# A change to a kernel

A Trainium2 kernel in Tile for eight cores. Each change is traced through the code before it is run; then its result is given, and at the end why.

## The inputs

From the reference program:

~~~python
D_MODEL = 1024
BATCH = 1
SEQ = 2048
DEPTH = 1
CHUNK = 64
Q_BLOCK = 128
N_MIXERS = 3
D_FF = 4 * D_MODEL
EPS = 1e-6
A_HEADS = 8
A_HEAD_DIM = D_MODEL // (2 * A_HEADS)
A_V_DIM = 2 * A_HEAD_DIM
POOL_WINDOWS = (2, 4, 8, 16)
POOL_GROUP = D_MODEL // len(POOL_WINDOWS)
C_HEADS = 8
C_HEAD_DIM = D_MODEL // C_HEADS
C_KV_HEADS = 2
IDX_HEADS = 8
IDX_DIM = 64
TOPK_MAX = 256
C_SPLIT_SIZES = (C_HEADS * C_HEAD_DIM, C_KV_HEADS * C_HEAD_DIM, C_KV_HEADS * C_HEAD_DIM,
                 IDX_HEADS * IDX_DIM, IDX_DIM, IDX_HEADS)
C_IN = sum(C_SPLIT_SIZES)
kernel_name = "hybrid_diffattn_pool_dsa_trunk"
_drawn_inputs = setup_float32
def setup_float32(seed: int = 0) -> dict:
    key = jax.random.key(0)
    ks = jax.random.split(key, 24)
    f32 = jnp.float32
    nA, nB, nC = _n_layers_of(0), _n_layers_of(1), _n_layers_of(2)
    def w(k, shape, fan_in, gain=1.0):
        return jax.random.normal(k, shape, f32) * (gain * fan_in ** -0.5)
    def g(k, shape):
        return 1.0 + 0.02 * jax.random.normal(k, shape, f32)
    def lam(k, shape):
        return 0.1 * jax.random.normal(k, shape, f32)
    return {
        "x": jax.random.normal(ks[0], (BATCH, SEQ, D_MODEL), f32),
        "norm1_g": g(ks[1], (DEPTH, D_MODEL)),
        "norm2_g": g(ks[2], (DEPTH, D_MODEL)),
        "a_w_in": w(ks[3], (nA, D_MODEL, 3 * D_MODEL), D_MODEL),
        "a_q_norm_g": g(ks[4], (nA, A_HEAD_DIM)),
        "a_k_norm_g": g(ks[5], (nA, A_HEAD_DIM)),
        "a_lambda_q1": lam(ks[6], (nA, A_HEAD_DIM)),
        "a_lambda_k1": lam(ks[7], (nA, A_HEAD_DIM)),
        "a_lambda_q2": lam(ks[8], (nA, A_HEAD_DIM)),
        "a_lambda_k2": lam(ks[9], (nA, A_HEAD_DIM)),
        "a_subln_g": g(ks[10], (nA, A_V_DIM)),
        "a_w_out": w(ks[11], (nA, A_HEADS * A_V_DIM, D_MODEL), A_HEADS * A_V_DIM, 0.5),
        "b_w_group": w(ks[12], (nB, len(POOL_WINDOWS), POOL_GROUP, POOL_GROUP), POOL_GROUP),
        "b_scale": g(ks[13], (nB, D_MODEL)),
        "c_w_in": w(ks[14], (nC, D_MODEL, C_IN), D_MODEL),
        "c_q_norm_g": g(ks[15], (nC, C_HEAD_DIM)),
        "c_k_norm_g": g(ks[16], (nC, C_HEAD_DIM)),
        "c_w_out": w(ks[17], (nC, C_HEADS * C_HEAD_DIM, D_MODEL), C_HEADS * C_HEAD_DIM, 0.5),
        "mlp_w1": w(ks[18], (DEPTH, D_MODEL, D_FF), D_MODEL),
        "mlp_w2": w(ks[19], (DEPTH, D_FF, D_MODEL), D_FF, 0.5),
    }
def setup_float32(seed=0):
    import zlib
    import numpy as np
    out = dict(_drawn_inputs(seed))
    spreads = {}
    factors = {'norm1_g': 3.651,
     'norm2_g': 4.854,
     'a_q_norm_g': 7.743,
     'a_k_norm_g': 6.673,
     'a_lambda_q1': 5.427,
     'a_lambda_k2': 8.0,
     'a_subln_g': 6.43}
    for name, (base, spread) in spreads.items():
        noise = np.random.default_rng([zlib.crc32(name.encode()), seed]).standard_normal(out[name].shape)
        drawn = base * np.exp(spread * noise) if base else spread * noise
        out[name] = __import__('jax').numpy.asarray(drawn.astype(out[name].dtype))
    for name, factor in factors.items():
        out[name] = (out[name] * factor).astype(out[name].dtype)
    return out
def setup_inputs():
    return {k: jnp.asarray(v).astype(jnp.bfloat16) for k, v in setup_float32(0).items()}
~~~

## The kernel

This version passes the check below.

~~~python
from contextlib import ExitStack
import concourse.bass as bass
import concourse.tile as tile
from concourse import mybir
from concourse.kernels.custom_comms.mesh import (
    tile_mesh_allgather_device,
    tile_mesh_alltoall_device,
)
from concourse.masks import make_identity
F32 = mybir.dt.float32
BF = mybir.dt.bfloat16
FH = mybir.dt.float16
AF = mybir.ActivationFunctionType
OP = mybir.AluOpType
AX = mybir.AxisListType
GROUPS = [list(range(8))]
EPS = 1e-6
NEG = -1.0e30
OFFLOAD = {}
PBUFS = 24
def input_shard_spec():
    return {}
def kernel(tc, ins, outs):
    nc = tc.nc
    x = ins["x"][0]
    w_in = ins["a_w_in"][0].rearrange("(t p) f -> p t f", p=128)
    w_out = ins["a_w_out"][0].rearrange("(t p) f -> p t f", p=128)
    w1d = ins["mlp_w1"][0].rearrange("(t p) f -> p t f", p=128)
    w2d = ins["mlp_w2"][0].rearrange("(t p) f -> p t f", p=128)
    out = outs[0][0]
    es = ExitStack()
    pid = nc.scalar.partition_id()
    with es, tc.manual_schedule(engines={mybir.EngineType.Pool}):
        cp = es.enter_context(tc.sbuf_pool(name="const", bufs=1))
        wp = es.enter_context(tc.sbuf_pool(name="wts", bufs=1))
        qes = ExitStack()
        qp = qes.enter_context(tc.sbuf_pool(name="qkv", bufs=1))
        nc.scalar.preload_act_table_set("natural_log_exp_and_others")
        xT = qp.tile([128, 8, 2048], BF, name="xT")
        wqt = qp.tile([128, 4, 384], F32, name="raw", bufs=2)
        wq = wqt[:].rearrange("p a b -> p (a b)").bitcast(BF).rearrange("p (t f) -> p t f", f=384)
        ws = qp.tile([128, 8, 384], FH, name="ws")
        g1 = cp.tile([128, 8], BF, name="g1")
        xres = cp.tile([128, 2, 1024], BF, name="xres")
        nc.scalar.dma_start(
            out=xres[:, 0:1, :], in_=x.rearrange("(b q) f -> q b f", b=2)[bass.ds(pid * 128, 128), 0:1, :]
        )
        nc.scalar.dma_start(
            out=xres[:, 1:2, :], in_=x.rearrange("(b q) f -> q b f", b=2)[bass.ds(pid * 128, 128), 1:2, :]
        )
        for j in range(3):
            nc.scalar.dma_start(
                out=wq[:, :, j * 128 : (j + 1) * 128],
                in_=w_in[:, :, bass.ds(pid * 128 + j * 1024, 128)],
            )
        nc.sync.dma_start(out=g1[:], in_=ins["norm1_g"][0].rearrange("(t p) -> p t", p=128))
        mine = cp.tile([128, 2], F32, name="mine")
        allsq = cp.tile([128, 8, 2], F32, name="allsq")
        xsq = qp.tile([128, 2, 1024], BF, name="xsq")
        for p in range(2):
            nc.scalar.activation(
                out=xsq[:, p, :], in_=xres[:, p, :], func=AF.Square, accum_out=mine[:, p : p + 1]
            )
        with tc.collective(replica_groups=GROUPS, shared_outs=[allsq[:]], sems=2) as cc:
            recv_sem, sent_sem = cc.sems
            inc = cc.remote_dma_broadcast_einops(
                allsq[:], mine[:], remote_sem=recv_sem, local_sem=sent_sem, repeat="R p f -> S p R f"
            )
            cc.wait_inc(recv_sem, inc, acquire=[allsq[:]])
            cc.wait_inc(
                sent_sem, nc.gpsimd.remote_dma_broadcast_local_sem_inc, acquire_for_writing=[mine[:]],
                block_collective=True,
            )
        sent = nc.gpsimd.memset(mine[:], 0.0)
        def load_x(a, b):
            d = nc.sync.dma_start_transpose(out=xT[:, :, a:b], in_=x[a:b, :])
            after(sent, d)
            return d
        def after(first, then):
            tc.add_manual_dep(
                then.ins, first.ins.name,
                mybir.DependencyInfo(mybir.DependencyClass.Sync, mybir.DependencyReason.DATA),
                reason="loads in the order of their need",
            )
        load_x(0, 128)
        gq = cp.tile([128, 1], BF, name="gq")
        gk = cp.tile([128, 1], BF, name="gk")
        for half in range(2):
            sl = slice(half * 64, half * 64 + 64)
            nc.gpsimd.dma_start(out=gq[sl, :], in_=ins["a_q_norm_g"].rearrange("o p -> p o"))
            nc.gpsimd.dma_start(out=gk[sl, :], in_=ins["a_k_norm_g"].rearrange("o p -> p o"))
        load_x(128, 256)
        for c in range(1, 8):
            lastx = load_x(c * 256, c * 256 + 256)
        gs = cp.tile([128, 1], BF, name="gs")
        lq = cp.tile([128, 4, 64], BF, name="lq")
        g2 = cp.tile([128, 1024], BF, name="g2")
        nc.gpsimd.dma_start(out=gs[:], in_=ins["a_subln_g"].rearrange("o p -> p o"))
        for j, n in enumerate(("a_lambda_q1", "a_lambda_k1", "a_lambda_q2", "a_lambda_k2")):
            nc.gpsimd.dma_start(out=lq[:, j, :], in_=ins[n][0].partition_broadcast(128))
        def late_loads():
            after(lastx, nc.sync.dma_start(out=g2[:], in_=ins["norm2_g"][0].partition_broadcast(128)))
        ident = cp.tile([128, 128], BF, name="ident")
        make_identity(nc, ident[:])
        identh = cp.tile([128, 128], FH, name="identh")
        nc.vector.tensor_copy(out=identh[:], in_=ident[:])
        ones = cp.tile([128, 1], BF, name="ones")
        nc.vector.memset(ones[:], 1.0)
        maskL = cp.tile([128, 128], BF, name="maskL")
        maskR = cp.tile([128, 128], BF, name="maskR")
        sel = cp.tile([128, 128], BF, name="sel")
        nc.gpsimd.memset(maskL[:], 0.0)
        nc.gpsimd.memset(maskR[:], 0.0)
        nc.gpsimd.memset(sel[:], 0.0)
        for r in (0, 64):
            nc.gpsimd.memset(maskL[r : r + 1, 0:64], 1.0)
            nc.gpsimd.memset(maskR[r : r + 1, 64:128], NEG)
            nc.gpsimd.memset(sel[r : r + 1, :], 1.0)
        epsc = cp.tile([128, 1], F32, name="epsc")
        nc.vector.memset(epsc[:], EPS)
        gqk = cp.tile([128, 1], F32, name="gqk")
        nc.vector.tensor_tensor(out=gqk[:], in0=gq[:], in1=gk[:], op=OP.mult)
        nc.vector.tensor_scalar(out=gqk[:], in0=gqk[:], scalar1=0.125, scalar2=None, op0=OP.mult)
        g1f = cp.tile([128, 8], F32, name="g1f")
        nc.vector.tensor_copy(out=g1f[:], in_=g1[:])
        for t in range(8):
            if t % 8 < 5:
                nc.vector.tensor_scalar(
                    out=ws[:, t, :], in0=wq[:, t, :], scalar1=g1f[:, t : t + 1], scalar2=None, op0=OP.mult
                )
            else:
                nc.scalar.activation(out=ws[:, t, :], in_=wq[:, t, :], func=AF.Copy, scale=g1f[:, t : t + 1])
        gsub = cp.tile([128, 1], F32, name="gsub")
        lprod = cp.tile([128, 2, 64], F32, name="lprod")
        lsum = cp.tile([128, 2], F32, name="lsum")
        lexp = cp.tile([128, 2], F32, name="lexp")
        cvec = cp.tile([128, 2], F32, name="cvec")
        def lambdas():
            nc.vector.tensor_scalar(out=gsub[:], in0=gs[:], scalar1=0.8, scalar2=None, op0=OP.mult)
            lqv = lq[:].rearrange("p (a b) d -> p a b d", b=2)
            nc.vector.tensor_tensor(out=lprod[:], in0=lqv[:, :, 0, :], in1=lqv[:, :, 1, :], op=OP.mult)
            nc.vector.tensor_reduce(out=lsum[:], in_=lprod[:], op=OP.add, axis=AX.X)
            nc.scalar.activation(out=lexp[:], in_=lsum[:], func=AF.Exp)
            nc.vector.memset(cvec[:], 1.0)
            nc.vector.scalar_tensor_tensor(
                out=cvec[:, 1:2], in0=lexp[:, 1:2], scalar=-0.2, in1=lexp[:, 0:1],
                op0=OP.add, op1=OP.subtract,
            )
        aes = ExitStack()
        at = aes.enter_context(tc.sbuf_pool(name="attn1", bufs=1, side="right"))
        psM = es.enter_context(tc.psum_pool(name="psM", bufs=2))
        psS = es.enter_context(tc.psum_pool(name="psS", bufs=2))
        psA = es.enter_context(tc.psum_pool(name="psA", bufs=2))
        qT = at.tile([128, 2048], FH, name="qT")
        kT = at.tile([128, 2048], FH, name="kT")
        vx = at.tile([128, 16, 132], BF, name="vx")
        nc.gpsimd.memset(vx[:, :, 128:129], 1.0)
        raws, ssqs = {}, {}
        rst = cp.tile([128, 4, 16], F32, name="rst")
        def rowstats():
            nc.vector.tensor_scalar(
                out=rst[:, 0, :].rearrange("p (b r) -> p b r", b=2), in0=allsq[:].rearrange("p r b -> p b r"),
                scalar1=1.0 / 1024, scalar2=EPS, op0=OP.mult, op1=OP.add,
            )
            nc.vector.tensor_scalar(out=rst[:, 1, :], in0=rst[:, 0, :], scalar1=EPS, scalar2=None, op0=OP.mult)
            nc.scalar.activation(out=rst[:, 2, :], in_=rst[:, 0, :], func=AF.Ln)
            nc.scalar.activation(out=rst[:, 3, :], in_=rst[:, 2, :], func=AF.Exp, scale=-0.5)
        def project(c):
            raw = raws[c] = qp.tile([128, 4, 384], F32, name="raw", bufs=2)
            ssq = ssqs[c] = qp.tile([128, 4, 4], F32, name="ssq", bufs=2)
            for t in range(4):
                i = c * 4 + t
                ps = psA.tile([128, 512], F32, name="acc")
                for d in range(8):
                    nc.tensor.matmul(
                        ps[:, 0:384], lhsT=xT[:, d, i * 128 : (i + 1) * 128], rhs=ws[:, d, :],
                        start=d == 0, stop=d == 7,
                    )
                nc.scalar.copy(out=raw[:, t, :], in_=ps[:, 0:384])
                sq = qp.tile([128, 256], BF, name="sq", bufs=2)
                nc.scalar.activation(out=sq[:], in_=ps[:, 0:256], func=AF.Square)
                nc.vector.tensor_reduce(
                    out=ssq[:, t, :], in_=sq[:].rearrange("p (a b) -> p a b", b=64), op=OP.add, axis=AX.X
                )
                yield
        def normalize(c):
            raw, ssq = raws[c], ssqs[c]
            st = qp.tile([128, 3, 16], F32, name="st", bufs=2)
            nc.vector.scalar_tensor_tensor(
                out=st[:, 0, :].rearrange("p (a b) -> p a b", b=4), in0=ssq[:], scalar=1.0 / 64,
                in1=rst[:, 1, c * 4 : c * 4 + 4].unsqueeze(2).broadcast_to([128, 4, 4]), op0=OP.mult, op1=OP.add,
            )
            nc.scalar.activation(out=st[:, 1, :], in_=st[:, 0, :], func=AF.Ln)
            nc.scalar.activation(out=st[:, 2, :], in_=st[:, 1, :], func=AF.Exp, scale=-0.5)
            yield
            pq = psA.tile([128, 2, 512], FH, name="acc")
            for t in range(4):
                i = c * 4 + t
                qk = qp.tile([128, 4, 64], FH, name="qk", bufs=2)
                nc.vector.tensor_tensor(
                    out=qk[:], in0=raw[:, t, 0:256].rearrange("p (a b) -> p a b", b=64),
                    in1=st[:, 2, t * 4 : t * 4 + 4].unsqueeze(2).broadcast_to([128, 4, 64]), op=OP.mult,
                )
                qkf = qk[:].rearrange("p a b -> p (a b)")
                nc.tensor.transpose(pq[:, 0, t * 128 : (t + 1) * 128], qkf[:, 0:128], identh[:])
                nc.tensor.transpose(pq[:, 1, t * 128 : (t + 1) * 128], qkf[:, 128:256], identh[:])
            nc.scalar.activation(
                out=qT[:, c * 512 : (c + 1) * 512], in_=pq[:, 0, :], func=AF.Copy, scale=gqk[:]
            )
            nc.scalar.copy(out=kT[:, c * 512 : (c + 1) * 512], in_=pq[:, 1, :])
            for t in range(4):
                nc.gpsimd.tensor_scalar(
                    out=vx[:, c * 4 + t, 0:128], in0=raw[:, t, 256:384], scalar1=rst[:, 3, c * 4 + t : c * 4 + t + 1], scalar2=None,
                    op0=OP.mult,
                )
            yield
        stages = [at.tile([128, 8, 128], BF, name=f"stage{p}") for p in range(2)]
        recv = [cp.tile([128, 8, 128], BF, name=f"recv{p}") for p in range(2)]
        P = {}
        mT = {}
        nqs = [at.tile([128, 4, 128], BF, name=f"nq{b}") for b in range(2)]
        for b in range(2):
            nc.gpsimd.memset(nqs[b][:], 0.0)
        def maxes(g):
            nq = nqs[g % 2]
            for t in range(4):
                i = 4 * g + t
                W = (i + 1) * 128
                nch = (W + 511) // 512
                cm = at.tile([128, 2, 4], F32, name="cm", bufs=2)
                nof = OFFLOAD.get(g, 0)
                if nof:
                    sb = at.tile([128, 2, 2, 512], BF, name="sb", bufs=2)
                for c in range(nch):
                    w = min(512, W - c * 512)
                    ps = [psM.tile([128, 512], F32, name="mx") for m in range(2)]
                    for m in range(2):
                        r = slice(m * 64, m * 64 + 64)
                        nc.tensor.matmul(
                            ps[m][:, 0:w], lhsT=qT[r, i * 128 : (i + 1) * 128], rhs=kT[r, c * 512 : c * 512 + w],
                            start=True, stop=True, skip_group_check=True,
                        )
                    if c == nch - 1:
                        for m in range(2):
                            r = slice(m * 64, m * 64 + 64)
                            nc.tensor.matmul(
                                ps[m][:, w - 128 : w], lhsT=maskL[r, :], rhs=maskR[r, :], start=False, stop=True,
                                skip_group_check=True,
                            )
                    if c < nof:
                        for m in range(2):
                            nc.scalar.copy(out=sb[:, c, m, :], in_=ps[m][:])
                        if c == nof - 1:
                            for k in range(1, nof):
                                nc.vector.tensor_tensor(out=sb[:, 0], in0=sb[:, 0], in1=sb[:, k], op=OP.max)
                            for h in (256, 128):
                                nc.vector.tensor_tensor(
                                    out=sb[:, 0, :, 0:h], in0=sb[:, 0, :, 0:h], in1=sb[:, 0, :, h : 2 * h], op=OP.max
                                )
                    else:
                        for m in range(2):
                            nc.vector.tensor_reduce(
                                out=cm[:, m, c : c + 1], in_=ps[m][:, 0:w], op=OP.max, axis=AX.X
                            )
                    yield
                if nof:
                    nc.vector.tensor_reduce(out=cm[:, :, nof - 1], in_=sb[:, 0, :, 0:128], op=OP.max, axis=AX.X)
                nqv = nq[:, t, :].rearrange("p (a b) -> p a b", b=64)[:, :, 0]
                nc.vector.tensor_reduce(out=nqv, in_=cm[:, :, max(0, nof - 1) : nch], op=OP.max, axis=AX.X, negate=True)
            pm = psA.tile([128, 4, 128], BF, name="acc")
            for t in range(4):
                nc.tensor.transpose(pm[:, t, :], nq[:, t, :], ident[:])
            mT[g] = at.tile([128, 4, 128], BF, name="mT", bufs=2)
            nc.scalar.copy(out=mT[g][:], in_=pm[:])
            yield
        def scores(g):
            mr = mT[g][:].rearrange("p a b -> p (a b)")
            for j in range(4 * g + 4):
                off = max(0, j - 4 * g) * 128
                ps = psS.tile([128, 2, 512], F32, name="s")
                for m in range(2):
                    r = slice(m * 64, m * 64 + 64)
                    nc.tensor.matmul(
                        ps[:, m, off:512], lhsT=kT[r, j * 128 : (j + 1) * 128],
                        rhs=qT[r, g * 512 + off : (g + 1) * 512],
                        start=True, stop=False, skip_group_check=True,
                    )
                for m in range(2):
                    r = slice(m * 64, m * 64 + 64)
                    nc.tensor.matmul(
                        ps[:, m, off:512], lhsT=sel[r, :], rhs=mr[r, off:512],
                        start=False, stop=True, skip_group_check=True,
                    )
                if j >= 4 * g:
                    for m in range(2):
                        r = slice(m * 64, m * 64 + 64)
                        nc.tensor.matmul(
                            ps[:, m, off : off + 128], lhsT=maskR[r, :], rhs=maskL[r, :],
                            start=False, stop=True, skip_group_check=True,
                        )
                pt = at.tile([128, 2, 512], BF, name="P", bufs=PBUFS)
                nc.scalar.activation(out=pt[:, :, off:512], in_=ps[:, :, off:512], func=AF.Exp)
                P[g, j] = pt
                yield
        def values(g):
            o = at.tile([128, 4, 128], F32, name="o", bufs=2)
            for t in range(4):
                i = 4 * g + t
                po = psA.tile([128, 512], F32, name="acc")
                for m in range(2):
                    for j in range(i + 1):
                        nc.tensor.matmul(
                            po[:, m * 132 : m * 132 + 129], lhsT=P[g, j][:, m, t * 128 : (t + 1) * 128],
                            rhs=vx[:, j, 0:129], start=j == 0, stop=j == i,
                        )
                    if m == 0:
                        yield
                pv = po[:, 0:264].rearrange("p (a b) -> p a b", b=132)
                rl = at.tile([128, 2], F32, name="rl", bufs=2)
                nc.vector.reciprocal(out=rl[:], in_=pv[:, :, 128])
                o1 = at.tile([128, 128], F32, name="o1", bufs=2)
                nc.vector.tensor_scalar(
                    out=o1[:], in0=pv[:, 1, 0:128], scalar1=rl[:, 1:2], scalar2=cvec[:, 1:2],
                    op0=OP.mult, op1=OP.mult,
                )
                nc.vector.scalar_tensor_tensor(
                    out=o[:, t, :], in0=pv[:, 0, 0:128], scalar=rl[:, 0:1], in1=o1[:], op0=OP.mult, op1=OP.add
                )
                yield
            osq = at.tile([128, 4, 128], F32, name="osq", bufs=1)
            nc.gpsimd.tensor_tensor(out=osq[:], in0=o[:], in1=o[:], op=OP.mult)
            ost = at.tile([128, 3, 4], F32, name="ost", bufs=2)
            nc.vector.tensor_reduce(out=ost[:, 0, :], in_=osq[:], op=OP.add, axis=AX.X)
            nc.scalar.activation(out=ost[:, 1, :], in_=ost[:, 0, :], func=AF.Ln, scale=1.0 / 128, bias=epsc[:])
            nc.scalar.activation(out=ost[:, 2, :], in_=ost[:, 1, :], func=AF.Exp, scale=-0.5)
            on = at.tile([128, 4, 128], BF, name="on", bufs=2)
            nc.gpsimd.tensor_tensor(
                out=on[:], in0=o[:], in1=ost[:, 2, :].unsqueeze(2).broadcast_to([128, 4, 128]), op=OP.mult
            )
            yield
            pot = psA.tile([128, 4, 128], BF, name="acc")
            for t in range(4):
                nc.tensor.transpose(pot[:, t, :], on[:, t, :], ident[:])
            t0 = g % 2 * 4
            nc.vector.tensor_scalar(
                out=stages[g // 2][:, t0 : t0 + 4, :], in0=pot[:], scalar1=gsub[:], scalar2=None, op0=OP.mult
            )
        wo = wp.tile([128, 8, 1024], BF, name="wo")
        w1 = [wp.tile([128, 8, 2048], BF, name="w1a"), None]
        chain = []
        late_loads()
        def load(out, in_):
            d = nc.sync.dma_start(out=out, in_=in_)
            after(chain[-2] if len(chain) >= 2 else lastx, d)
            chain.append(d)
        for j in range(4):
            load(wo[:, j * 2 : j * 2 + 2, :], w_out[:, j * 2 : j * 2 + 2, :])
        for j in range(8):
            load(w1[0][:, j, :], w1d[:, j, 0:2048])
        def a2a(p):
            tile_mesh_alltoall_device(tc, recv[p][:], stages[p][:], replica_groups=GROUPS)
        def seq(*parts):
            for q in parts:
                if callable(q):
                    q()
                else:
                    yield from q
        def together(*lanes):
            lanes = [[g, n, 0] for g, n in lanes]
            while lanes:
                lane = min(lanes, key=lambda q: q[2] / q[1])
                lane[2] += 1
                if next(lane[0], StopIteration) is StopIteration:
                    lanes.remove(lane)
        rowstats()
        together((project(0), 4))
        together((project(1), 4), (normalize(0), 2))
        together((seq(normalize(1), project(2)), 6), (maxes(0), 5))
        together((seq(normalize(2), project(3)), 6), (maxes(1), 9), (scores(0), 4))
        together((maxes(2), 13), (scores(1), 8), (seq(normalize(3), lambdas, values(0)), 12))
        qes.close()
        wp2 = es.enter_context(tc.sbuf_pool(name="wts2", bufs=1, reuse_waits="tile"))
        w1[1] = wp2.tile([128, 8, 2048], BF, name="w1b")
        for j in range(8):
            load(w1[1][:, j, :], w1d[:, j, 2048:4096])
        uT = [wp2.tile([128, 8, 128], BF, name=f"uT{p}") for p in range(2)]
        hs = [wp2.tile([128, 1024], F32, name=f"hs{p}") for p in range(2)]
        def outproj(p):
            h = hs[p]
            for c in range(2):
                py = psA.tile([128, 512], F32, name="acc")
                for t in range(8):
                    nc.tensor.matmul(
                        py[:], lhsT=recv[p][:, t, :], rhs=wo[:, t, c * 512 : (c + 1) * 512],
                        start=t == 0, stop=t == 7,
                    )
                nc.vector.tensor_tensor(
                    out=h[:, c * 512 : (c + 1) * 512], in0=py[:], in1=xres[:, p, c * 512 : (c + 1) * 512], op=OP.add
                )
            u = wp2.tile([128, 1024], BF, name="u", bufs=2)
            hst = wp2.tile([128, 4], F32, name="hst", bufs=2)
            nc.scalar.activation(out=u[:], in_=h[:], func=AF.Square, accum_out=hst[:, 0:1])
            nc.scalar.activation(out=hst[:, 1:2], in_=hst[:, 0:1], func=AF.Ln, scale=1.0 / 1024, bias=epsc[:])
            nc.scalar.activation(out=hst[:, 2:3], in_=hst[:, 1:2], func=AF.Exp, scale=-0.5)
            nc.vector.scalar_tensor_tensor(
                out=u[:], in0=h[:], scalar=hst[:, 2:3], in1=g2[:], op0=OP.mult, op1=OP.mult
            )
            return u
        def transpose_u(p, u):
            pu = psA.tile([128, 8, 128], BF, name="acc")
            for t in range(8):
                nc.tensor.transpose(pu[:, t, :], u[:, t * 128 : (t + 1) * 128], ident[:])
            nc.vector.tensor_copy(out=uT[p][:], in_=pu[:])
        def mlp1(p):
            hT = (wp2 if p == 0 else mp).tile([128, 32, 128], BF, name=f"hT{p}")
            for f in range(4):
                ph = psS.tile([128, 2, 512], F32, name="s")
                phv = ph[:].rearrange("p a (b c) -> p (a b) c", c=128)
                for j in range(8):
                    ff = f * 8 + j
                    for t in range(8):
                        nc.tensor.matmul(
                            phv[:, j, :], lhsT=w1[ff // 16][:, t, ff % 16 * 128 : (ff % 16 + 1) * 128],
                            rhs=uT[p][:, t, :], start=t == 0, stop=t == 7,
                        )
                rl2 = wp2.tile([128, 8, 128], BF, name="rl2", bufs=2)
                nc.scalar.activation(out=rl2[:], in_=phv, func=AF.Relu)
                nc.vector.tensor_tensor(out=hT[:, f * 8 : f * 8 + 8, :], in0=rl2[:], in1=rl2[:], op=OP.mult)
            return hT
        def mlp2(p, hT):
            for c in range(2):
                py = psA.tile([128, 512], F32, name="acc")
                for ff in range(32):
                    nc.tensor.matmul(
                        py[:], lhsT=hT[:, ff, :], rhs=w2[ff // 16][:, ff % 16, c * 512 : (c + 1) * 512],
                        start=ff == 0, stop=ff == 31,
                    )
                ot = mp.tile([128, 512], BF, name="ot", bufs=2)
                nc.vector.tensor_tensor(out=ot[:], in0=py[:], in1=hs[p][:, c * 512 : (c + 1) * 512], op=OP.add)
                every = mp.tile([128, 8, 512], BF, name="every", bufs=1)
                tile_mesh_allgather_device(
                    tc, every[:], ot[:], "R p f -> S p R f", replica_groups=GROUPS
                )
                nc.sync.dma_start(
                    out=out[p * 1024 : (p + 1) * 1024, c * 512 : (c + 1) * 512].rearrange(
                        "(r p) f -> p r f", p=128
                    ),
                    in_=every[:],
                )
        together((maxes(3), 17), (scores(2), 12), (seq(values(1), lambda: a2a(0)), 10))
        together((scores(3), 16), (values(2), 10))
        u0 = outproj(0)
        together((values(3), 10))
        transpose_u(0, u0)
        a2a(1)
        hT0 = mlp1(0)
        aes.close()
        mp = es.enter_context(tc.sbuf_pool(name="mlp", bufs=1, side="right", reuse_waits="tile"))
        w2 = [mp.tile([128, 16, 1024], BF, name=f"w2{k}") for k in range(2)]
        for j in range(16):
            load(w2[j // 8][:, j % 8 * 2 : j % 8 * 2 + 2, :], w2d[:, j * 2 : j * 2 + 2, :])
        transpose_u(1, outproj(1))
        hT1 = mlp1(1)
        mlp2(0, hT0)
        mlp2(1, hT1)
~~~

## The check

Each version is built for the chip and then run in the instruction-level simulator with its race detector on. The run must end, and the outputs must be finite and agree with the reference within bounds. A version can fail by a data race, a semaphore race, a deadlock, NaN or inf, wrong values, a read of memory that it has not written, or a refusal by the build. The simulator fills memory that was never written with NaN and refuses most reads of bytes that still belong to an earlier tile. Tile gives a tile its slot at its first write; tiles of one tag take their slots in the order in which the code first writes them, while other ready work may be reordered; a deadlock over slots is found when the kernel is built. The race detector takes semaphore waits and drains, with what follows from them, as order. Queue order serves between TensorE's matmuls and transposes, except in the row-tile case below; on another engine it does not order a compute instruction's write after an earlier compute instruction's read, whatever the distance. It also counts as data races, when nothing orders them, two engines on one PSUM bank and 32-partition quadrant, reads included; two matmuls from different row tiles of one tiling mode into one bank and quadrant; and two Pool instructions in which different Q7 cores both read or both write the same 16 partitions, the cores being counted from each operand's start partition. A wait on an engine's compute instruction covers its earlier compute instructions. Most reads of SBUF or PSUM bytes last written under another tensor's name are refused, padding included.

## Change 1, to the kernel above

~~~diff
--- before.py
+++ after.py
@@ -176,6 +176,8 @@
                         ps[:, 0:384], lhsT=xT[:, d, i * 128 : (i + 1) * 128], rhs=ws[:, d, :],
                         start=d == 0, stop=d == 7,
                     )
+                    if d in (1, 3, 5):
+                        yield
                 nc.scalar.copy(out=raw[:, t, :], in_=ps[:, 0:384])
                 sq = qp.tile([128, 256], BF, name="sq", bufs=2)
                 nc.scalar.activation(out=sq[:], in_=ps[:, 0:256], func=AF.Square)
@@ -304,6 +306,7 @@
                 yield
         def values(g):
             o = at.tile([128, 4, 128], F32, name="o", bufs=2)
+            ost = at.tile([128, 3, 4], F32, name="ost", bufs=2)
             for t in range(4):
                 i = 4 * g + t
                 po = psA.tile([128, 512], F32, name="acc")
@@ -326,15 +329,20 @@
                 nc.vector.scalar_tensor_tensor(
                     out=o[:, t, :], in0=pv[:, 0, 0:128], scalar=rl[:, 0:1], in1=o1[:], op0=OP.mult, op1=OP.add
                 )
+                if g == 3:
+                    nc.vector.scalar_tensor_tensor(
+                        out=o1[:], in0=o[:, t, :], scalar=1.0, in1=o[:, t, :], op0=OP.mult, op1=OP.mult,
+                        accum_out=ost[:, 0, t : t + 1],
+                    )
                 yield
-            osq = at.tile([128, 4, 128], F32, name="osq", bufs=1)
-            nc.gpsimd.tensor_tensor(out=osq[:], in0=o[:], in1=o[:], op=OP.mult)
-            ost = at.tile([128, 3, 4], F32, name="ost", bufs=2)
-            nc.vector.tensor_reduce(out=ost[:, 0, :], in_=osq[:], op=OP.add, axis=AX.X)
+            if g < 3:
+                osq = at.tile([128, 4, 128], F32, name="osq", bufs=1)
+                nc.gpsimd.tensor_tensor(out=osq[:], in0=o[:], in1=o[:], op=OP.mult)
+                nc.vector.tensor_reduce(out=ost[:, 0, :], in_=osq[:], op=OP.add, axis=AX.X)
             nc.scalar.activation(out=ost[:, 1, :], in_=ost[:, 0, :], func=AF.Ln, scale=1.0 / 128, bias=epsc[:])
             nc.scalar.activation(out=ost[:, 2, :], in_=ost[:, 1, :], func=AF.Exp, scale=-0.5)
             on = at.tile([128, 4, 128], BF, name="on", bufs=2)
-            nc.gpsimd.tensor_tensor(
+            (nc.gpsimd if g < 3 else nc.vector).tensor_tensor(
                 out=on[:], in0=o[:], in1=ost[:, 2, :].unsqueeze(2).broadcast_to([128, 4, 128]), op=OP.mult
             )
             yield
@@ -365,6 +373,11 @@
                     q()
                 else:
                     yield from q
+        def some(gen, n):
+            for _ in range(n):
+                if next(gen, StopIteration) is StopIteration:
+                    return
+                yield
         def together(*lanes):
             lanes = [[g, n, 0] for g, n in lanes]
             while lanes:
@@ -373,11 +386,12 @@
                 if next(lane[0], StopIteration) is StopIteration:
                     lanes.remove(lane)
         rowstats()
-        together((project(0), 4))
-        together((project(1), 4), (normalize(0), 2))
-        together((seq(normalize(1), project(2)), 6), (maxes(0), 5))
-        together((seq(normalize(2), project(3)), 6), (maxes(1), 9), (scores(0), 4))
-        together((maxes(2), 13), (scores(1), 8), (seq(normalize(3), lambdas, values(0)), 12))
+        together((project(0), 16))
+        together((project(1), 16), (normalize(0), 2))
+        p2 = project(2)
+        together((seq(normalize(1), some(p2, 7)), 9), (maxes(0), 5))
+        together((seq(p2, normalize(2)), 11), (maxes(1), 9), (scores(0), 4))
+        together((maxes(2), 13), (scores(1), 8), (seq(project(3), normalize(3), lambdas), 18), (values(0), 10))
         qes.close()
         wp2 = es.enter_context(tc.sbuf_pool(name="wts2", bufs=1, reuse_waits="tile"))
         w1[1] = wp2.tile([128, 8, 2048], BF, name="w1b")
~~~

### Trace

1. The hunks in the diff's order.
 - `project`: `yield` after d = 1, 3, 5. One `acc` tile (psA, 2 slots) now stays open across yields, and a `project` yields 16 times.
 - `values`: `ost` is made before the t loop, tag `ost`, 2 slots.
 - `values`, g == 3: `scalar_tensor_tensor` on VectorE writes `o1` and accumulates into `ost[:, 0, t:t+1]`. `osq` and its reduce run only for g < 3.
 - `values`, g == 3: the `on` multiply moves from Pool to VectorE.
 - `some(gen, n)`: takes n steps of a generator.
 - The five `together` lines: `project(2)` is split 7 + 9, `project(3)` moves a phase later, and `lambdas` and `values(0)` move into separate lanes.

2. `project` across yields, in PSUM. `psM` has 2 tiles of one bank, `psS` 2 tiles of two banks, `psA` 2 tiles of one bank: 2 + 4 + 2 = 8 banks, unchanged. Each `acc` tile has its own bank. Its group starts at d = 0 and stops at d = 7, and matmuls of other tiles in between go to other banks, so `start` clears no foreign bits. The Trainium skill's PSUM page limits that clearing to the bank of the output.

3. Could `acc` slots lock up? With `project(1)` open, `normalize(0)` opens `pq` and empties it within one step, so two tiles live in two slots. In the last phase the `project(3)` tile and a `po` from `values(0)` can both be open. A third `acc` tile needs a release. The remaining matmuls of the two open tiles write to slots already held, and they need only `xT`, `ws`, `P` and `vx`. Other ready work may be reordered ahead of a waiting third tile, so no cycle is forced by the printed lines. Whether the builder really goes past it is not shown.

4. `raw`, 2 slots: `wqt`, raw0, raw1, raw2, raw3. raw1 replaces `wqt`, whose last readers are the `ws` scalings. raw2 replaces raw0, first written at the fourth step of `p2`, after `normalize(0)` has finished in the second phase. raw3 replaces raw1, used up by `normalize(1)` in the third. Each release precedes the new write in the code.

5. The split of `project(2)`. Seven steps end t = 0 (four yields) and leave t = 1 after d = 5. `p2` then gives 9 more yields before `normalize(2)`, which finds `raws[2]` and `ssqs[2]` complete. The lane is 9 + 2 = 11, as written. The `some` lane is 2 + 7 = 9, as written.

6. `qT` and `kT` for the last phase. `maxes(2)` reads query tiles 8 to 11 and key columns 0 to 1535. Those are c = 0 to 2, all written once `normalize(2)` has ended in the fourth phase. `scores(1)` reads `mT[1]`, written by the last step of `maxes(1)`. `values(0)` reads `P[0, 0..3]` from `scores(0)` and `vx` tiles 0 to 3 from `normalize(0)`. These readers have their writers before them.

7. `values(0)` has further inputs, among them `cvec[:, 1:2]` as `scalar2` of the `o1` instruction, and `gsub[:]` in the last `tensor_scalar`. Who writes them? Only `lambdas`, with `nc.vector.memset(cvec[:], 1.0)`, the `scalar_tensor_tensor` into `cvec[:, 1:2]`, and `out=gsub[:]`. Before, the lane read `seq(normalize(3), lambdas, values(0))`, so `lambdas` was issued first. Now it reads `(seq(project(3), normalize(3), lambdas), 18), (values(0), 10)`. Does `together` still put `lambdas` ahead of the first use?

8. The lanes by hand, choosing the least steps/n.
 - The first four picks go to maxes, scores, seq and values in turn: 1/13 = 0.077, 1/8 = 0.125, 1/18 = 0.056, 1/10 = 0.100.
 - Next is seq (2/18 = 0.111), then maxes (2/13 = 0.154), then values at 0.100.
 - That second step of `values(0)` resumes after the `m == 0` yield. It issues the m = 1 matmuls, the `reciprocal`, and `nc.vector.tensor_scalar(out=o1[:], ..., scalar2=cvec[:, 1:2], ...)`.
 - At that point seq has had two steps, both inside `project(3)`, t = 0.

9. When does `lambdas` run? `project(3)` yields 16 times and `normalize(3)` twice. `seq` calls `lambdas` on its 19th step, when its ratio is 18/18 = 1.0. `values(0)` has 9 yields, and its tenth step, taken at 9/10 = 0.9, ends it with the `gsub` read. The seq lane is then at most at 17/18 or so. All four `cvec` reads and the `gsub` read are therefore issued before `lambdas` is called.

10. Can Tile's dependency tracking mend that? It follows accesses as traced. For a read with no earlier write there is no read-after-write edge; the later memset becomes the write after this read. Reordering of ready work cannot put it first. Nothing else writes `cvec` or `gsub`: `cp.tile` only declares them, and `cp` has no other tile of those names. So `cvec` is read as bytes never written, before its tile even has a slot by a first write.

11. The g == 3 path, briefly. `o1` is overwritten after `o[:, t, :]` has consumed it, with VectorE dependencies tracked by Tile. The four accumulator columns t = 0 to 3 cover `ost[:, 0, :]` before the `Ln`. Operands are SBUF fp32, one [P, 4] slice at a time, and `on` on VectorE has both inputs in SBUF at partition 0. `ost` early has only its first write matter, and 2 slots suffice since each `values` ends before the next begins.

12. Weighing. The slot question of step 3 is a possibility resting on builder behaviour. The read of `cvec` in step 8 is fixed by the lane arithmetic and holds on every schedule. The forecast is a refused read of never-written memory at the first `o1` of `values(0)`; if it were let through, the NaN fill would spread into `o`. A refusal or a deadlock over the slotless tile is the less likely shape of the same fault.

Verdict before the run: it reads memory that it has not written, or goes out of bounds (chance of passing: 3 in 100).

### Result

The version read memory that it had not written, or went out of bounds.

~~~text
concourse.bass_interp.WorkerFailure: Worker process crashed during simulation: 1 (exit code 1), 2 (exit code 1), 3 (exit code 1), 4 (exit code 1), 5 (exit code 1), 6 (exit code 1), 7 (exit code 1), 8 (exit code 1)
Worker 1 raised RuntimeError: Attempt to read data for sbuf tensor cvec_194 (id: 32) accessed memory that's uninitialized
(The other workers' errors are in this exception's `raised`, and on stderr.)
~~~

## Trying a fix

Steps 7 to 10 found this fault. The message's `cvec_194` (id 32) is the `cvec` tile that `values(0)` reads before `lambdas` writes it; `gsub` has the same slip. Putting `lambdas` at the head of the `values(0)` lane cures both and leaves `project(2)` split.

~~~diff
--- before.py
+++ after.py
@@ -392,5 +392,5 @@
         together((seq(normalize(1), some(p2, 7)), 9), (maxes(0), 5))
         together((seq(p2, normalize(2)), 11), (maxes(1), 9), (scores(0), 4))
-        together((maxes(2), 13), (scores(1), 8), (seq(project(3), normalize(3), lambdas), 18), (values(0), 10))
+        together((maxes(2), 13), (scores(1), 8), (seq(project(3), normalize(3)), 18), (seq(lambdas, values(0)), 10))
         qes.close()
         wp2 = es.enter_context(tc.sbuf_pool(name="wts2", bufs=1, reuse_waits="tile"))
~~~

`seq` calls `lambdas` within the lane's first step, before anything of `values(0)`, so both tiles are written before their reads. The lane keeps its 9 yields and no tile is added. The failed version got through the build into simulation, which speaks against the slot deadlock of step 3. What remains is what the first fault may have hidden: the `accum_out` sum at g == 3 and its agreement in value. That risk looks small. Chance of passing: 87 in 100.

The patched version passed the check.

The pass confirms that `lambdas` issued ahead of `values(0)` cures the fault: `cvec` and `gsub` now hold their values when read. The order added is what the data needs. The yields in `project`, the split of `project(2)`, the later `project(3)`, the separate lane of `values(0)` and the g == 3 path of the change stay. The head of the `seq(project(3), normalize(3))` lane would also do, since its first step is taken before that of `values(0)`. The patched version was not run on a chip.

## Why change 1 failed

The deciding rule, that bytes must be written before they are read, is the check's. Tile orders a write behind reads of the same tile that the code issued earlier, so it kept the late writes late. In the first kernel `seq(normalize(3), lambdas, values(0))` gave the right order within one lane. A chip would be harmed (not run): by the code, the read takes whatever bytes SBUF held.

The trace in hindsight. The forecast was right. Step 8 decided it, and its ratios and those of step 9 recount correctly.

Step 11 is false in "one [P, 4] slice at a time": each instruction reads `o[:, t, :]`, [128, 128], and accumulates into `ost[:, 0, t : t + 1]`, [128, 1].

Step 3 rested on unseen builder behaviour. The patched version keeps the open `acc` tile and runs `project(3)`, `maxes(2)` and `values(0)` side by side with the same lane counts, and it built and passed, so that slot doubt closes. It also keeps the g == 3 VectorE path.

Step 12 left a build refusal or deadlock open. The message comes from simulation, so the build accepted the early read.

To carry over. When a generator is moved out of a `seq` into its own `together` lane, list each tile it reads that a part left in another lane writes, and compute from steps/n which is issued first.
